# Reordering the seven block products in the gate-projection run, and spreading the output-gate preparation over its tail

A Trainium2 kernel in Tile, reviewed for correctness before it was run.

## The reference

~~~python
import math
import jax, jax.numpy as jnp
from jax import lax
import numpy as np
D_MODEL = 2048
BATCH = 1
SEQ = 512
DEPTH = 1
CHUNK = 64
N_META = 16
QB = 128
N_BUCKETS = 32
MAX_DISTANCE = 128
A_HEADS = 8
A_HEAD_DIM = 128
KV_RANK = 256
IDX_HEADS = 16
IDX_DIM = 64
TOPK_MAX = 256
B_HEADS = 8
B_QK_DIM = 64
B_V_DIM = 128
A_WIDTH = A_HEADS * A_HEAD_DIM
B_WIDTH = B_HEADS * B_V_DIM
IN_SIZES = (A_WIDTH, KV_RANK, A_WIDTH, IDX_HEADS * IDX_DIM, IDX_DIM, IDX_HEADS,
            2 * B_HEADS * B_QK_DIM, 2 * B_HEADS * B_QK_DIM, B_WIDTH, B_WIDTH,
            D_MODEL, D_MODEL)
IN_WIDTH = (3 * A_WIDTH + KV_RANK + IDX_HEADS * IDX_DIM + IDX_DIM + IDX_HEADS
            - A_WIDTH + 4 * B_HEADS * B_QK_DIM + 2 * B_WIDTH + 2 * D_MODEL)
EPS = 1e-6
kernel_name = "chunk_causal_dsa_diffattn_gated_hybrid"
def rms_norm(x, g):
    xf = x.astype(jnp.float32)
    y = xf * lax.rsqrt(jnp.mean(xf * xf, axis=-1, keepdims=True) + EPS)
    return (y * g.astype(jnp.float32)).astype(x.dtype)
def layer_norm(x, g, b):
    xf = x.astype(jnp.float32)
    mu = jnp.mean(xf, axis=-1, keepdims=True)
    var = jnp.mean(jnp.square(xf - mu), axis=-1, keepdims=True)
    y = (xf - mu) * lax.rsqrt(var + EPS)
    return (y * g.astype(jnp.float32) + b.astype(jnp.float32)).astype(x.dtype)
def chunk_id(pos):
    return jnp.where(pos < N_META, 0, 1 + (pos - N_META) // CHUNK)
def t5_bucket(rel):
    nb = N_BUCKETS // 2
    max_exact = nb // 2
    ret = jnp.where(rel > 0, nb, 0)
    n = jnp.abs(rel)
    nf = jnp.maximum(n, 1).astype(jnp.float32)
    large = max_exact + (jnp.log(nf / max_exact) / math.log(MAX_DISTANCE / max_exact)
                         * (nb - max_exact)).astype(jnp.int32)
    large = jnp.minimum(large, nb - 1)
    return ret + jnp.where(n < max_exact, n, large)
def hybrid_layer(h, layer, rel_bias, pre_w, w_in, kv_norm_w, w_uk, w_uv, ikn_w, ikn_b,
                 lam_p, subln_w, w_o_a, w_o_b, w_out, post_w):
    Bsz, T, _ = h.shape
    u = rms_norm(h, pre_w)
    proj = u @ w_in
    split_at = np.cumsum(np.array(IN_SIZES))[:-1].tolist()
    q_a, ckv, z_a, iq, ik, iw, q_b, k_b, v_b, z_b, g_a, g_b = jnp.split(proj, split_at, axis=-1)
    q_a = q_a.reshape(Bsz, T, A_HEADS, A_HEAD_DIM)
    ckv = rms_norm(ckv, kv_norm_w)
    iq = iq.reshape(Bsz, T, IDX_HEADS, IDX_DIM)
    ik = layer_norm(ik, ikn_w, ikn_b)
    iw = iw * (IDX_HEADS ** -0.5 * IDX_DIM ** -0.5)
    q_b = q_b.reshape(Bsz, T, B_HEADS, 2, B_QK_DIM)
    k_b = k_b.reshape(Bsz, T, B_HEADS, 2, B_QK_DIM)
    v_b = v_b.reshape(Bsz, T, B_HEADS, B_V_DIM)
    k1, k2 = k_b[..., 0, :], k_b[..., 1, :]
    lam_init = 0.8 - 0.6 * math.exp(-0.3 * layer)
    lp = lam_p.astype(jnp.float32)
    lam = jnp.exp(jnp.sum(lp[0] * lp[1])) - jnp.exp(jnp.sum(lp[2] * lp[3])) + lam_init
    bias_a = rel_bias[:, :A_HEADS]
    bias_b = rel_bias[:, A_HEADS:]
    kpos = jnp.arange(T)
    k_cid = chunk_id(kpos)
    n_blk = -(-T // QB)
    Tp = n_blk * QB
    q_pos = jnp.arange(Tp).reshape(n_blk, QB)
    topk = min(TOPK_MAX, T // 4)
    def to_blocks(a):
        a = jnp.pad(a, [(0, 0), (0, Tp - T)] + [(0, 0)] * (a.ndim - 2))
        return a.reshape((Bsz, n_blk, QB) + a.shape[2:]).swapaxes(0, 1)
    def from_blocks(a):
        return a.swapaxes(0, 1).reshape((Bsz, Tp) + a.shape[3:])[:, :T]
    a_scale = A_HEAD_DIM ** -0.5
    def dsa_block(args):
        q, bq, bw, qp = args
        qc = chunk_id(qp)
        s = jnp.einsum('bqhd,bsd->bqhs', bq, ik)
        score = jnp.einsum('bqhs,bqh->bqs', jax.nn.relu(s), bw).astype(jnp.float32)
        allowed = k_cid[None, :] <= qc[:, None]
        score = jnp.where(allowed[None], score, -jnp.inf)
        _, idx = lax.top_k(score, topk)
        valid = k_cid[idx] <= qc[None, :, None]
        sel = jax.vmap(lambda c, i: c[i])(ckv, idx)
        q_lat = jnp.einsum('bqhd,rhd->bqhr', q, w_uk)
        logits = jnp.einsum('bqhr,bqkr->bqhk', q_lat, sel).astype(jnp.float32) * a_scale
        bias = bias_a[t5_bucket(idx - qp[None, :, None])]
        logits = logits + jnp.swapaxes(bias, 2, 3).astype(jnp.float32)
        logits = jnp.where(valid[:, :, None, :], logits, -jnp.inf)
        p = jax.nn.softmax(logits, axis=-1).astype(sel.dtype)
        o_lat = jnp.einsum('bqhk,bqkr->bqhr', p, sel)
        o = jnp.einsum('bqhr,rhd->bqhd', o_lat, w_uv)
        return o.reshape(Bsz, QB, A_WIDTH)
    b_scale = B_QK_DIM ** -0.5
    def diff_block(args):
        q1, q2, qp = args
        qc = chunk_id(qp)
        allowed = (k_cid[None, :] <= qc[:, None])[None, None]
        bias = bias_b[t5_bucket(kpos[None, :] - qp[:, None])]
        bias = jnp.transpose(bias, (2, 0, 1))[None].astype(jnp.float32)
        def probs(q, k):
            l = jnp.einsum('bqhd,bshd->bhqs', q, k).astype(jnp.float32) * b_scale + bias
            return jax.nn.softmax(jnp.where(allowed, l, -jnp.inf), axis=-1)
        attn = probs(q1, k1) - lam * probs(q2, k2)
        return jnp.einsum('bhqs,bshd->bqhd', attn.astype(v_b.dtype), v_b)
    o_a = from_blocks(lax.map(dsa_block, (to_blocks(q_a), to_blocks(iq), to_blocks(iw), q_pos)))
    o_b = from_blocks(lax.map(diff_block, (to_blocks(q_b[..., 0, :]), to_blocks(q_b[..., 1, :]), q_pos)))
    o_b = (rms_norm(o_b, subln_w) * (1.0 - lam_init)).reshape(Bsz, T, B_WIDTH)
    y_a = (o_a * jax.nn.silu(z_a)) @ w_o_a
    y_b = (o_b * jax.nn.silu(z_b)) @ w_o_b
    mix = jax.nn.sigmoid(g_a) * y_a + jax.nn.sigmoid(g_b) * y_b
    out = mix @ w_out
    return h + rms_norm(out, post_w)
def setup_inputs(seed: int = 0) -> dict:
    key = jax.random.key(seed)
    ks = jax.random.split(key, 18)
    f32 = jnp.float32
    nrm = lambda k, shape, s: jax.random.normal(k, shape, f32) * s
    L = DEPTH
    return {
        "x": nrm(ks[0], (BATCH, SEQ, D_MODEL), 1.0),
        "meta_tokens": nrm(ks[1], (N_META, D_MODEL), 1.0),
        "rel_bias": nrm(ks[2], (N_BUCKETS, A_HEADS + B_HEADS), 0.5),
        "pre_norm_w": 1.0 + nrm(ks[3], (L, D_MODEL), 0.02),
        "w_in": nrm(ks[4], (L, D_MODEL, IN_WIDTH), D_MODEL ** -0.5),
        "kv_norm_w": 1.0 + nrm(ks[5], (L, KV_RANK), 0.02),
        "w_uk": nrm(ks[6], (L, KV_RANK, A_HEADS, A_HEAD_DIM), KV_RANK ** -0.5),
        "w_uv": nrm(ks[7], (L, KV_RANK, A_HEADS, A_HEAD_DIM), KV_RANK ** -0.5),
        "idx_k_norm_w": 1.0 + nrm(ks[8], (L, IDX_DIM), 0.02),
        "idx_k_norm_b": nrm(ks[9], (L, IDX_DIM), 0.02),
        "diff_lambda": nrm(ks[10], (L, 4, B_QK_DIM), 0.1),
        "diff_subln_w": 1.0 + nrm(ks[11], (L, B_V_DIM), 0.02),
        "w_o_a": nrm(ks[12], (L, A_WIDTH, D_MODEL), A_WIDTH ** -0.5),
        "w_o_b": nrm(ks[13], (L, B_WIDTH, D_MODEL), B_WIDTH ** -0.5),
        "w_out": nrm(ks[14], (L, D_MODEL, D_MODEL), D_MODEL ** -0.5),
        "post_norm_w": 1.0 + nrm(ks[15], (L, D_MODEL), 0.02),
    }
def reference(x, meta_tokens, rel_bias, pre_norm_w, w_in, kv_norm_w, w_uk, w_uv,
              idx_k_norm_w, idx_k_norm_b, diff_lambda, diff_subln_w, w_o_a, w_o_b,
              w_out, post_norm_w):
    Bsz = x.shape[0]
    meta = jnp.broadcast_to(meta_tokens[None].astype(x.dtype), (Bsz, N_META, x.shape[-1]))
    h = jnp.concatenate([meta, x], axis=1)
    for l in range(DEPTH):
        h = hybrid_layer(h, l, rel_bias, pre_norm_w[l], w_in[l], kv_norm_w[l], w_uk[l], w_uv[l],
                         idx_k_norm_w[l], idx_k_norm_b[l], diff_lambda[l], diff_subln_w[l],
                         w_o_a[l], w_o_b[l], w_out[l], post_norm_w[l])
    return h[:, N_META:]
_drawn_inputs = setup_inputs
def setup_inputs(seed=0):
    import zlib
    import numpy as np
    out = dict(_drawn_inputs(seed))
    spreads = {}
    factors = {'kv_norm_w': 8.0,
     'idx_k_norm_w': 4.185,
     'idx_k_norm_b': 4.735,
     'diff_subln_w': 3.893,
     'post_norm_w': 3.881}
    for name, (base, spread) in spreads.items():
        noise = np.random.default_rng([zlib.crc32(name.encode()), seed]).standard_normal(out[name].shape)
        drawn = base * np.exp(spread * noise) if base else spread * noise
        out[name] = __import__('jax').numpy.asarray(drawn.astype(out[name].dtype))
    for name, factor in factors.items():
        out[name] = (out[name] * factor).astype(out[name].dtype)
    return out
~~~

## The kernel before

This version passed the check below.

Parts that the change does not touch are left out, as marked.

~~~python
from contextlib import ExitStack
import numpy as np
import concourse.bass as bass
import concourse.tile as tile
from concourse import mybir
from concourse.masks import make_identity
from concourse import bass_isa
from concourse._compat import with_exitstack
F32 = mybir.dt.float32
F32R = mybir.dt.float32r
F16 = mybir.dt.float16
BF16 = mybir.dt.bfloat16
I32 = mybir.dt.int32
AF = mybir.ActivationFunctionType
ALU = mybir.AluOpType
AX = mybir.AxisListType
PSUM = bass.MemoryType.PSUM
P = 128
D = 2048
KT = D // P
NM = 16
SEQ = 512
T = NM + SEQ
TH = T // 2
NH = 8
NIH = 16
NB = SEQ // P
NKB = [NM + P * (b + 1) for b in range(NB)]
NLB = [max(n, 256) for n in NKB]
TOPK = min(256, T // 4)
EPS = 1e-6
LAM_INIT = 0.2
A_SCALE = 128.0 ** -0.5
B_SCALE = 0.125
IW_SCALE = 1.0 / 32.0
NF = 656
NEG = -1.0e30
TAKEN = -3.4e38
DENIED = -1.0e38
PAD = -2.0e38
OFF_QA, OFF_CKV, OFF_ZA, OFF_IQ, OFF_IK = 0, 1024, 1280, 2304, 3328
OFF_QB, OFF_KB, OFF_VB, OFF_ZB, OFF_GA, OFF_GB = 3408, 4432, 5456, 6480, 7504, 9552
TILES = ([("ckv", j, OFF_CKV + P * j) for j in range(2)] + [("ik", 0, OFF_IK)]
# ... lines 44 to 50 left out
NFIRST = 5
EXP1 = 2.0 ** 23
SFIELD, UFIELD = 203.0, 51.0
MBUF = 10
NDIRECT = 4
OUT_ORDER = (1, 2, 6, 7, 5, 3, 4)
TIDX = {(n, j): i - NFIRST for i, (n, j, _) in enumerate(TILES)}
# ... lines 58 to 60 left out
def layer_kernel(ctx, tc, xt_d, xn_d, cols_d, w0_d, wi_d, wkv_d, wo_d, wout_d, lam_d, post_d,
                 oh_d, rb_d, out_d):
    nc = tc.nc
    fscr = nc.dram_tensor("bias_by_distance", [NIH, NF], F32, kind="Internal")
    frep = nc.dram_tensor("bias_rows", [NIH, P, NF], F32, kind="Internal")
    HB = [P, 512]
    uscr = [nc.dram_tensor(f"u{k}_f32", HB, F32, kind="Internal").ap() for k in range(KT)]
    oscr = [nc.dram_tensor(f"o{i}_f32", HB, F32, kind="Internal").ap() for i in range(2 * NH)]
    gscr = [nc.dram_tensor(f"og{i}_f32", HB, F32, kind="Internal").ap() for i in range(2 * NH)]
    sscr = [[nc.dram_tensor(f"sg{a}_{c}", HB, F32, kind="Internal").ap() for c in range(KT)] for a in range(2)]
    tscr = [nc.dram_tensor(f"wout_t{i + 1}", [8, P, 1024], F32, kind="Internal").ap() for i in range(4)]
    msq = nc.dram_tensor("o_sumsq", [NH, 512], F32, kind="Internal").ap()
    zscr = nc.dram_tensor("o_sums", [NH, 512], F32, kind="Internal").ap()
    rsq = nc.dram_tensor("o_rstd", [NH, 512], F32, kind="Internal").ap()
    const = ctx.enter_context(tc.tile_pool(name="const", bufs=1))
    wpool = ctx.enter_context(tc.tile_pool(name="wpool", bufs=2))
    opool = ctx.enter_context(tc.tile_pool(name="opool", bufs=1))
    upool = ctx.enter_context(tc.tile_pool(name="upool", bufs=1))
    ps = ctx.enter_context(tc.tile_pool(name="ps", bufs=4, space=PSUM))
    ident = const.tile([P, P], F32, name="ident")
    make_identity(nc, ident)
    ones = const.tile([P, P], F32, name="ones")
    nc.vector.memset(ones, 1.0)
    eps = const.tile([P, 1], F32, name="eps")
    nc.vector.memset(eps, EPS)
    cols = const.tile([P, 21], F32, name="cols")
    nc.scalar.dma_start(cols, cols_d)
    gsub = const.tile([P, 1], F32, name="gsub")
    nc.vector.tensor_scalar(gsub, cols[:, 20:21], 1.0 - LAM_INIT, None, op0=ALU.mult)
    gs = const.tile([P, KT], F32, name="gs")
    few = const.tile([P, 16], F32, name="few")
# ... lines 92 to 98 left out
    def psum():
        return ps.tile([P, 512], F32, tag="a", name="acc")
    def squares(src, dst):
        junk = wpool.tile([P, 1024], BF16, tag="junk", name="junk", bufs=1)
# ... lines 103 to 105 left out
        j = junk[:, :n]
        if len(src.shape) == 3:
            j = j.rearrange("p (a b) -> p a b", a=src.shape[1])
        nc.scalar.activation(j, src, AF.Square, accum_out=dst)
    def over_rows(ssq):
        r = wpool.tile([P, 8], F32, tag="rows", name="rows", bufs=4)[:, :ssq.shape[1]]
        nc.gpsimd.partition_all_reduce(r, ssq, P, bass_isa.ReduceOp.max)
        return r
    def power_of_two(r, ex):
        e = wpool.tile([P, 2], F32, tag="exp", name="exp", bufs=3)
# ... lines 116 to 120 left out
        sc = wpool.tile([P, 2], I32, tag="scale", name="scale", bufs=6)
# ... lines 122 to 129 left out
    def convert(src, shape, slots=None):
        raw = (wpool if slots is None else state["rawpool"]).tile(shape, F32, tag="raw", name="raw", bufs=4 if slots is None else 2)
# ... lines 132 to 134 left out
        hi = wpool.tile(shape, F32R, tag="hi", name="hi", bufs=2)
        nc.scalar.copy(hi, raw)
        lo = wpool.tile(shape, F32R, tag="lo", name="lo", bufs=2)
        nc.vector.tensor_sub(lo, raw, f32(hi))
        return hi, lo
    def split_parts(raw, slots):
        parts = [pool.tile([P, 512], F32R, tag=tag, name="wt") for pool, tag in slots]
# ... lines 142 to 145 left out
    def split16(hi, lo, src, s):
        nc.scalar.activation(hi, src, AF.Copy, scale=s)
        nc.vector.scalar_tensor_tensor(lo, src, s, hi, op0=ALU.mult, op1=ALU.subtract)
    def raw_tile():
        state["raws"] += 1
        if state["raws"] % 3 == 0 and "rawx" in state:
            return state["rawx"].tile([P, 8, P], F32, tag="rawx", name="raw", bufs=2)
        return wpool.tile([P, 8, P], F32, tag="raw", name="raw", bufs=4)
    class Unit:
        def __init__(self, n, j):
            self.key, self.raw = (n, j), []
            self.ssq = wpool.tile([P, 2], F32, tag="ssq", name="ssq", bufs=4)
            for hf in range(2):
                self.raw.append(raw_tile())
                nc.sync.dma_start(self.raw[-1], wi_d[TIDX[n, j], :, 8 * hf:8 * hf + 8, :])
        def bound(self, hf):
# ... lines 162 to 164 left out
        def scale(self):
            self.s, self.un = power_of_two(self.rows, uex[self.key[0] == "qb"])
            self.hi = wpool.tile([P, KT, P], F16, tag="hi", name="hi", bufs=2)
            self.lo = wpool.tile([P, KT, P], F16, tag="lo", name="lo", bufs=2)
        def split(self, hf):
            k = slice(8 * hf, 8 * hf + 8)
            split16(self.hi[:, k], self.lo[:, k], self.raw[hf], self.s)
    units = {"todo": [], "now": [], "use": None}
    def advance(hf):
        q = units["now"]
# ... lines 175 to 178 left out
        if q:
            q[0].split(hf)
        if len(q) > 1:
            q[1].bound(hf)
        if hf == 0 and units["todo"]:
            q.append(Unit(*units["todo"].pop(0)))
        return units["use"]
    def first_units(todo):
        units["todo"] = list(todo)
        a = Unit(*units["todo"].pop(0))
        a.bound(0)
        a.bound(1)
        b = Unit(*units["todo"].pop(0))
        units["now"] = [a, b]
        a.scale()
# ... lines 194 to 203 left out
    def prefetch(n):
        q = state["stream"]
        while len(state["ready"]) < n and state["pos"] < len(q):
            e = q[state["pos"]]
            spare = state["spare"][e[2] % 2] if e[0] == "out" and e[2] % 4 >= 2 else None
            state["ready"].append((e[:3],) + convert(e[3], e[4], spare))
            state["pos"] += 1
    def weights(n, j, hf):
# ... lines 212 to 216 left out
    def wt_load(pool, tags):
# ... lines 218 to 220 left out
        for tag, (ci, di) in zip(tags, ((0, 0), (0, 1), (1, 0), (1, 1))):
            t.append(pool.tile(HB, F32, tag=tag, name="wt"))
            d = nc.sync.dma_start(t[-1], wout_d[ci, di, k, :, 512 * n:512 * n + 512])
            tc.keep_in_program_order(d)
        wt["loaded"].append((k, n, t))
    def wt_sums():
        k, n, (b11, b12, b21, b22) = wt["loaded"].pop(0)
# ... lines 228 to 269 left out
    lgp = lgs.enter_context(tc.tile_pool(name="lgp", bufs=2, space=PSUM))
    keep = attn.enter_context(tc.tile_pool(name="keep", bufs=1))
    SC = [keep.tile([P, NKB[b]], F32, name=f"sc{b}") for b in range(NB)]
    ckH = [keep.tile([P, T], F32R, name=f"ckh{r}") for r in range(2)]
    ckL = [keep.tile([P, T], F32R, name=f"ckl{r}") for r in range(2)]
    IKH = keep.tile([P, T], F32R, name="ikh")
    IKL = keep.tile([P, T], F32R, name="ikl")
    iwn = keep.tile([P, NB, NIH], F32, name="iwn")
    def lgt():
        return lgp.tile([P, 2, 512], F32, tag="lg", name="lg")
# ... lines 280 to 284 left out
    xp32 = xg.enter_context(tc.tile_pool(name="xp32", bufs=1, reuse_waits="tile"))
    xH = [xp32.tile([P, T], F32R, name=f"xh{k}") for k in range(KT)]
    xL = [xp32.tile([P, T], F32R, name=f"xl{k}") for k in range(KT)]
    prep = ExitStack()
    pp = prep.enter_context(tc.tile_pool(name="prep", bufs=1, reuse_waits="tile"))
    xT = [opool.tile([P, T], F32, tag=f"o{k}", name=f"x{k}") for k in range(KT)]
    def first_weights(kp, c0, c1):
        raw = wpool.tile([P, 2, 3 * P], F32, tag="raw", name="raw3", bufs=4)[:, :, :c1 - c0]
        hi = wpool.tile([P, 2, 3 * P], F32R, tag="hi", name="hi3", bufs=2)[:, :, :c1 - c0]
        lo = wpool.tile([P, 2, 3 * P], F32R, tag="lo", name="lo3", bufs=2)[:, :, :c1 - c0]
# ... lines 295 to 299 left out
    m8p = keep.tile([P, 8], F32, name="m8p")
    nc.vector.memset(m8p, 0.0)
    def wide_f32(k, name):
        return upool.tile([P, T], F32, tag=f"u{k}", name=name)
# ... lines 304 to 307 left out
    rstd = xp32.tile([P, T], F32, name="rstd")
# ... lines 309 to 311 left out
    for kp in range(KT // 2):
# ... lines 313 to 318 left out
        for k in (2 * kp, 2 * kp + 1):
            nc.scalar.activation(xH[k], xT[k], AF.Copy, scale=cols[:, k:k + 1])
            nc.vector.scalar_tensor_tensor(xL[k], xT[k], cols[:, k:k + 1], f32(xH[k]),
                                           op0=ALU.mult, op1=ALU.subtract)
        if kp + 1 < KT // 2:
            nxt = first_weights(kp + 1, 0, 3 * P)
        for k in range(max(0, 3 * kp - 1), min(KT, 3 * kp + 2)):
            if k < 2:
                nc.scalar.activation(sacc[k], xT[k], AF.Square)
            else:
                sq = pp.tile([P, T], F32, tag="sq", name="sq", bufs=3)
# ... lines 330 to 350 left out
    for r in range(2):
        c = wide_f32(12 + r, "ckv")
        nc.vector.tensor_mul(split2(c), halves(pc[r]), split2(rstd))
        ckv.append(c)
    nat = pp.tile([P, NB + 1, P], F32, name="nat")
    ikn = nat[:, :, :64]
    st = pp.tile([P, NB + 1], F32, name="st")
    stb = st.unsqueeze(2).to_broadcast([P, NB + 1, 64])
    sqc = pp.tile([P, T], F32, tag="sq", name="sqc", bufs=3)
    sqd = pp.tile([P, T], F32, tag="sq", name="sqd", bufs=3)
    rkv = wide_f32(10, "rkv")
    def side0():
# ... lines 363 to 371 left out
        nc.vector.tensor_scalar(st, st, 1.0 / 64, None, op0=ALU.mult)
        nc.vector.tensor_tensor(ikn, ikn, stb, ALU.subtract)
        sqi = pp.tile([P, T], F32, tag="sq", name="sqi", bufs=3)[:, :(NB + 1) * 64].rearrange("p (a b) -> p a b", b=64)
        nc.vector.tensor_mul(sqi, ikn, ikn)
# ... lines 376 to 408 left out
    def bias_rows():
# ... lines 410 to 412 left out
        fsb = pp.tile([NIH, NF], F32, name="fsb")
        nc.vector.tensor_copy(split2(fsb), pf[:NIH, :, :NF // 2])
        nc.scalar.dma_start(fscr.ap(), fsb)
    def u_scale():
        g2 = pp.tile([P, KT], F32, name="g2")
        gsum = pp.tile([P, 1], F32, name="gsum")
# ... lines 419 to 423 left out
    def normalise(k):
        (nc.vector if k % 5 == 0 else nc.gpsimd).tensor_mul(xT[k], xT[k], rstd)
        nc.scalar.dma_start(uscr[k], xT[k][:, NM:T])
        u = upool.tile([P, 2, T], F16, tag=f"u{k}", name=f"u{k}")
# ... lines 428 to 432 left out
    for kp in range(KT // 2):
        hi, lo = nxt.pop(0)
        if kp + 2 < KT // 2:
            nxt.append(first_weights(kp + 2, 3 * P, 5 * P))
        for k in (2 * kp, 2 * kp + 1):
            for j in range(2):
# ... lines 439 to 451 left out
    ldot = pp.tile([P, 2], F32, name="ldot")
# ... lines 453 to 460 left out
    def stack64(psrc, scale, qpool, tag, bufs):
        q1 = qpool.tile([P, 512], F32R, tag=tag, name="q1", bufs=bufs)
        q2 = qpool.tile([P, 512], F32R, tag=tag, name="q2", bufs=bufs)
# ... lines 464 to 466 left out
        nc.vector.scalar_tensor_tensor(q1[64:], psrc[:64], a, f32(q1[:64]),
                                       op0=ALU.mult, op1=ALU.subtract)
        nc.vector.scalar_tensor_tensor(q2[:64], psrc[64:], b, f32(q2[64:]),
                                       op0=ALU.mult, op1=ALU.subtract)
        return q1, q2
    def mm2(out, st_, mH, mL):
# ... lines 473 to 475 left out
    ip = idx.enter_context(tc.tile_pool(name="idx", bufs=1, reuse_waits="tile"))
    def scores(q, h):
# ... lines 478 to 484 left out
        for t in range(2):
            s = slice(TH * t, TH * t + TH)
            mm2(lg3[:, t, :TH], q[:, 3 * P:], IKH[:, s], IKL[:, s])
        srcs.append(halves(lg3))
        for b in range(NB):
            r = ip.tile([P, T], F32, tag="relu", name="relu", bufs=3)
# ... lines 491 to 497 left out
    BIAS_ORDER = list(range(NH, NIH)) + list(range(NH))
    pend = []
    NORMAL, KN = [2, 1, 2, 1, 2, 1, 2, 1, 1, 1, 1, 1], list(range(KT))
# ... lines 501 to 522 left out
    state["rawx"] = rawx.enter_context(tc.tile_pool(name="rawx", bufs=1, reuse_waits="tile", side="right"))
    units["now"].append(Unit(*units["todo"].pop(0)))
    lg1 = attn.enter_context(tc.tile_pool(name="lg1", bufs=4, reuse_waits="tile", space=PSUM))
    def bank1():
        return lg1.tile([P, 512], F32, tag="s", name="s")
    ap_ = attn.enter_context(tc.tile_pool(name="attn", bufs=1, reuse_waits="tile"))
    def topk_ops():
        for b in range(NB):
            n = NKB[b]
            yield lambda b=b, n=n: nc.vector.memset(SC[b][:64, n - 64:n], DENIED)
            full, rest = divmod(TOPK, 8)
            for r in range(full + (rest > 0)):
                def rnd(b=b, r=r):
                    m8 = ap_.tile([P, 8], F32, tag="mx", name="m8", bufs=MXB)
# ... lines 537 to 541 left out
                yield rnd
            yield lambda b=b: nc.vector.tensor_scalar(SC[b], SC[b], -3.0e38, NEG, op0=ALU.is_gt, op1=ALU.mult)
    nc.vector.memset(m8p, PAD)
    topk = topk_ops()
    MXB = 3
    TK = [4, 3, 3, 3, 3, 3] + [2, 1, 2, 1, 2, 1] * 6 + [1, 1, 1, 0, 0, 0]
# ... lines 548 to 553 left out
    Z1 = ap_.tile([P, NH * NB], F32, name="Z1")
    PH = ap_.tile([P, 11, P], F32R, name="PH")
    PL = ap_.tile([P, 11, P], F32R, name="PL")
    MS = ap_.tile([80, 512], F32R, name="MS")
    VS = [ap_.tile([80, P], F32R, name=f"VS{i}") for i in range(4)]
    for z_ in (PH[:, 0, :], PL[:, 0, :], MS, *VS):
        nc.gpsimd.memset(f32(z_), 0.0)
    KT_SLOTS = [slice(2, 6), slice(6, 9), slice(9, 11), slice(0, 2)]
# ... lines 562 to 565 left out
    def bias_tile(h):
        g = ap_.tile([P, T], F32, tag="G", name="G", bufs=2)
# ... lines 568 to 570 left out
    def softmax(srcs, bias, dst, mx, z):
        at = 0
        for i, x in enumerate(srcs):
# ... lines 574 to 576 left out
            at += n
        nc.scalar.activation(dst, dst, AF.Exp, bias=mx[:, len(srcs) - 1:len(srcs)], scale=-1.0, accum_out=z)
    def p_tiles():
        return [ap_.tile([P, NKB[b]], F32, tag=f"pr{b}", name=f"pr{b}") for b in range(NB)]
    def pv_steps(pr, VH, VL, VM, done):
        def tpose(out, b, s):
            nc.tensor.transpose(out, pr[b][:, s], ident)
        def tr():
# ... lines 585 to 587 left out
            for g in groups:
                pt = psum()
                for i, (kt, b) in enumerate(g):
                    tpose(pt[:, i * P:(i + 1) * P], b, slice(NM + kt * P, NM + (kt + 1) * P))
                src = pt[:, :len(g) * P]
                s = slice(at, at + len(g))
                nc.scalar.copy(PH[:, s, :].rearrange("p a b -> p (a b)"), src)
                nc.vector.tensor_sub(PL[:, s, :].rearrange("p a b -> p (a b)"), src,
                                     f32(PH[:, s, :]).rearrange("p a b -> p (a b)"))
                at += len(g)
            pt = bank1()
            for b in range(NB):
# ... lines 600 to 612 left out
    def b_attend(h, q, kk, vt):
# ... lines 614 to 616 left out
        def vprep():
# ... lines 618 to 621 left out
            vh = ap_.tile([P, 4, P], F32R, tag="v", name="vh", bufs=4)
            vl = ap_.tile([P, 4, P], F32R, tag="v", name="vl", bufs=4)
# ... lines 624 to 628 left out
        def blk(b):
            mx = ap_.tile([P, 8], F32, tag="mx", name="mx", bufs=MXB)
            z = ap_.tile([P, 2], F32, tag="z", name="z", bufs=3)
# ... lines 632 to 634 left out
            dst = [pr[b], ap_.tile([P, T], F32, tag="p2", name="p2", bufs=4)[:, :n]]
            for m in range(2):
                qs = slice(b * P, (b + 1) * P)
                src = []
                for s in [slice(0, NLB[b])] if b < 3 else [slice(0, TH), slice(TH, T)]:
                    lg = bank1()
                    nc.tensor.matmul(lg[:, :s.stop - s.start], q[m][:, qs], kk[m][:, s], start=True, stop=False)
                    nc.tensor.matmul(lg[:, :s.stop - s.start], q[2 + m][:, qs], kk[2][:, s], start=False, stop=True)
                    src.append(lg[:, :n if b < 3 else TH])
                softmax(src, gb, dst[m], mx[:, 2 * m:2 * m + 2], z[:, 0:1] if m else zs)
            nc.vector.reciprocal(z[:, 1:2], z[:, 0:1])
            nc.vector.tensor_scalar(z[:, 1:2], z[:, 1:2], zs, nlam, op0=ALU.mult, op1=ALU.mult)
            nc.vector.scalar_tensor_tensor(dst[0], dst[1], z[:, 1:2], dst[0], op0=ALU.mult, op1=ALU.add)
        def done(o):
            ob = opool.tile(HB, F32, tag=f"o{h % 2}", name="ob")
            nc.scalar.copy(ob, o)
            nc.sync.dma_start(oscr[NH + h], ob)
            sq = opool.tile(HB, F32, tag=f"o{2 + h % 2}", name="sqo")
# ... lines 653 to 655 left out
            row = opool.tile(HB, F32, tag=f"o{4 + h % 2}", name="row")
            nc.scalar.copy(row[:1], pm[:1])
            nc.sync.dma_start(msq[h:h + 1], row[:1])
        def vsel(key):
            return lambda kt: Vn[key][:, kt, :]
        return ([vprep] + [lambda b=b: blk(b) for b in range(NB)]
                + pv_steps(pr, vsel("h"), vsel("l"), lambda: VS[h % 4], done))
    QZ = [[ap_.tile([P, 512], F32R, name=f"qz{x}{m}") for m in range(2)] for x in range(2)]
    for x in range(2):
# ... lines 665 to 672 left out
    def kstack(acc, un):
        kh = [ap_.tile([P, T], F32R, tag="kk", name="kh", bufs=6) for _ in range(2)]
        kl = ap_.tile([P, T], F32R, tag="kk", name="kl", bufs=6)
        for t in range(2):
            s = slice(TH * t, TH * t + TH)
            for m in range(2):
                hs = slice(64 * m, 64 * m + 64)
                nc.scalar.activation(kh[m][hs, s], acc[t][hs, :TH], AF.Copy, scale=un[hs])
                nc.vector.scalar_tensor_tensor(kl[hs, s], acc[t][hs, :TH], un[hs], f32(kh[m][hs, s]),
                                               op0=ALU.mult, op1=ALU.subtract)
        for m in range(2):
            hs, os_ = slice(64 * m, 64 * m + 64), slice(64 - 64 * m, 128 - 64 * m)
# ... lines 685 to 687 left out
    def small_weights(j):
        for i, n in enumerate(("wuk", "wuv")):
            raw = opool.tile([P, 2, 256], F32, tag=f"o{14 + i}", name="raw2")
            nc.sync.dma_start(raw, wkv_d[j, :, i])
            hi, lo = [ap_.tile([P, 2, 256], F32R, tag=n + x, name=n + x) for x in "hl"]
# ... lines 693 to 695 left out
    def a_keys(j):
        hi, lo = small.pop(("wuk", j))
        ks = []
        for i in range(2):
            kh = ap_.tile([P, T], F32R, tag="kk", name="kah", bufs=6)
            kl = ap_.tile([P, T], F32R, tag="kk", name="kal", bufs=6)
            for t in range(2):
# ... lines 703 to 708 left out
                nc.vector.tensor_sub(kl[:, s], acc[:, :TH], f32(kh[:, s]))
            ks.append((kh, kl))
        return ks
    def a_values(j):
        hi, lo = small.pop(("wuv", j))
        vs = [[ap_.tile([P, 4, P], F32R, tag="v", name="va", bufs=4) for _ in range(2)] for _ in range(2)]
# ... lines 715 to 729 left out
    def a_attend(h, q, kk, v):
# ... lines 731 to 734 left out
        def blk(b):
            mx = ap_.tile([P, 8], F32, tag="mx", name="mx", bufs=MXB)
            n = NKB[b]
            gm = ap_.tile([P, T], F32, tag="p2", name="gm", bufs=4)
# ... lines 739 to 742 left out
            for s in [slice(0, NLB[b])] if b < 3 else [slice(0, TH), slice(TH, T)]:
                lg = bank1()
                mm3(lg[:, :s.stop - s.start], qh[:, qs], ql[:, qs], kh[:, s], kl[:, s], True, True)
                src.append(lg[:, :n if b < 3 else TH])
            z = mx[:, 2:3]
            softmax(src, gm[:, :n], e, mx[:, 0:2], z)
            nc.vector.reciprocal(z, z)
            nc.scalar.activation(e, e, AF.Copy, scale=z)
        def done(o):
            ob = opool.tile(HB, F32, tag=f"o{h % 2}", name="ob")
            nc.scalar.copy(ob, o)
            nc.sync.dma_start(oscr[h], ob)
        return ([lambda b=b: blk(b) for b in (2, 3, 1, 0)]
                + pv_steps(pr, lambda kt: v[0][:, kt, :], lambda kt: v[1][:, kt, :],
                           lambda: VS[h % 4], done))
    pending = []
    def step(n=1):
# ... lines 760 to 764 left out
    for h in range(NH):
        for acc, un in proj_q("qb", h):
            step(2 if len(pending) == 7 else 1)
            between()
        q = qstack(acc, un, h)
# ... lines 770 to 781 left out
        vt = ap_.tile([P, T], F32, tag="vt", name="vt", bufs=1)
        for t in range(2):
            nc.scalar.activation(vt[:, t * TH:(t + 1) * TH], acc[t][:, :TH], AF.Copy, scale=un)
        step(len(pending))
        pending = b_attend(h, q, kk, vt)
    TS = {}
    def t_prep(k, ua, ub, t0, t1):
# ... lines 789 to 797 left out
        for i, t in ((0, t0), (2, t1)):
            hl = opool.tile([P, 2, 512], F16, tag=f"o{2 * k + i // 2}", name="tu")
# ... lines 800 to 803 left out
    def t_stage(k):
        o = [opool.tile(HB, F32, tag=f"o{x}", name="ts") for x in ([], [14, 15], [12, 13, 14, 15])[(k < 7) + (k < 6)]]
        return o + [ap_.tile([P, T], F32, tag="p2", name="ts", bufs=4)[:, :512] for _ in range(4 - len(o))]
    run_topk(1000)
    def put_sums():
        pt = psum()
        nc.tensor.transpose(pt[:NH * NB, :P], Z1, ident)
        zt = ap_.tile([NH * NB, P], F32, name="zt")
        nc.scalar.copy(zt, pt[:NH * NB, :P])
        nc.sync.dma_start(zscr.rearrange("h (b p) -> (h b) p", p=P), zt)
    for h in range(NH):
        if h % 2 == 0:
            ks = a_keys(h // 2)
        step(len(pending) - 2)
        for acc, un in proj_q("qa", h):
            step()
        una = wpool.tile([P, 1], F32, tag="una", name="una", bufs=2)
        nc.vector.tensor_scalar(una, un, A_SCALE, None, op0=ALU.mult)
        qh = ap_.tile([P, 512], F32R, tag="q", name="qh", bufs=4)
        ql = ap_.tile([P, 512], F32R, tag="q", name="ql", bufs=4)
        nc.scalar.activation(qh, acc, AF.Copy, scale=una)
        nc.vector.scalar_tensor_tensor(ql, acc, una, f32(qh), op0=ALU.mult, op1=ALU.subtract)
        if h % 2 == 0:
            vs = a_values(h // 2)
# ... lines 828 to 832 left out
        if h < NH - 1:
            t_prep(h + 1, *t_stage(h + 1))
    step(len(pending) - 2)
    early = []
    for h in range(2):
        for acc, un in proj_q("za", h):
            step()
        early.append((acc, un))
    attn.close()
    ps2 = ctx.enter_context(tc.tile_pool(name="ps2", bufs=4, reuse_waits="tile", space=PSUM))
    FACT = {1: ("A11", "B11"), 2: ("A12", "B21"), 3: ("S4", "B22"), 4: ("A22", "T4"),
            5: ("S1", "T1"), 6: ("S2", "T2"), 7: ("S3", "T3")}
    cnt = {"bank": 0, "conv": 0}
    def bank():
        pp_, tag = ((ps2, "b"), (ps, "a"))[cnt["bank"] % 2]
        cnt["bank"] += 1
        return pp_.tile([P, 512], F32, tag=tag, name="acc")
    class Pair:
        CHAIN = {1: "x", 6: "x", 7: "x", 4: "x", 5: "z", 3: "z", 2: "y"}
# ... lines 852 to 854 left out
        def fetch(self):
            self.r = self.load()
            self.ssq = wpool.tile([P, 4], F32, tag="ssq4", name="ssq", bufs=3)
# ... lines 858 to 863 left out
        def q(self, nm):
            self.v[nm] = self.pool().tile([P, 256], F32, tag="q", name=f"q{nm}", bufs=5)
# ... lines 866 to 882 left out
            if i == 1:
                self.con.early()
            if i in (1, 5, 6):
                nc.scalar.copy(self.q(i), acc)
            elif i == 2:
                self.con.tiles()
                nc.vector.tensor_add(self.con.r[0][:, :256], acc, v[1])
            elif i == 7:
                nc.vector.tensor_add(self.con.r[1][:, 256:], acc, v[5])
            elif i == 3:
                nc.vector.tensor_add(self.con.r[0][:, 256:], acc, v[6])
                r = self.con.r[0]
                nc.scalar.activation(r, r, self.con.func, scale=self.un)
                self.con.end(0)
            elif i == 4:
                r = self.con.r[1]
                nc.scalar.activation(r[:, 256:], r[:, 256:], self.con.func, scale=self.un)
                nc.scalar.activation(r[:, :256], acc, self.con.func, scale=self.un)
                self.con.end(1)
    QUADS = ("A11", "A21", "A12", "A22")
    FIRST, ORDER = (1, 2, 5, 6, 3, 7), (1, 5, 0, 6, 2, 3, 7)
    WT_AT = (58, 76, 94, 112)
    class Run:
        def __init__(self, pairs, ahead=3):
            self.pairs, self.ahead = pairs, ahead
            self.todo = [(0, i) for i in FIRST]
            for x in range(1, len(pairs)):
                self.todo += [(x, i) if i else (x - 1, 4) for i in ORDER]
            self.todo.append((len(pairs) - 1, 4))
            self.begin = {x: self.todo.index((x, 1)) for x in range(len(pairs))}
            self.at = {}
            for x in range(len(pairs)):
                b = self.begin[x]
                if x >= 2:
                    self.at.setdefault(self.begin[x - 1] - 2, []).append(pairs[x].fetch)
                if x >= 1:
                    for y in range(4):
                        self.at.setdefault(b - 8 + y, []).append(lambda x=x, y=y: pairs[x].bound(y))
                    self.at.setdefault(b - 4, []).append(pairs[x].scale)
        def prep(self, n):
            if n < len(self.todo):
                PREP[self.todo[n][1]](self.pairs[self.todo[n][0]])
        def run(self, hooks=None):
            for n in range(-2, 0):
                for f in self.at.get(n, ()):
                    f()
            for n, (x, i) in enumerate(self.todo):
                for f in self.at.get(n, ()):
                    f()
                self.prep(n + self.ahead)
                for f in (hooks or {}).get(n - len(self.todo), ()):
                    f()
                if n in WT_AT:
                    wt_load(ogpool, [f"og{12 + y}" for y in range(4)])
                if n - 5 in WT_AT:
                    wt_sums()
                self.pairs[x].mm(i)
    ogpool = ctx.enter_context(tc.tile_pool(name="ogpool", bufs=1, reuse_waits="tile"))
    state["ogpool"] = ogpool
    zg = ExitStack()
    zp = zg.enter_context(tc.tile_pool(name="zp", bufs=1, reuse_waits="tile"))
    def wide(nm, bufs=5):
        return zp.tile(HB, F32, tag="r", name=nm, bufs=bufs)
    rv, zv = [zp.tile([P, 32], F32, name=n) for n in ("rv", "zv")]
# ... lines 947 to 953 left out
    def load_o(i):
        o = [ogpool.tile(HB, F32, tag=f"og{4 * (i % 2) + x}", name="o") for x in range(1 + i // NH)]
# ... lines 956 to 960 left out
    ogq = zp.tile([P, 2 * NH], F32, name="ogq")
# ... lines 962 to 973 left out
        return uH[kk][:, NM + c:NM + c + 256], uL[kk][:, NM + c:NM + c + 256]
    def direct(nm):
        def prep(pr):
            pr.w[nm] = [zp.tile([P, 8, P], F16, tag=x, name=x, bufs=5) for x in ("wh", "wl")]
            split16(*pr.w[nm], pr.r[nm], pr.s)
        return prep
    def summed(nm, eng, x, op, y, tag):
        def prep(pr):
            t = zp.tile([P, 8, P], F32, tag=tag, name=nm)
            eng.tensor_tensor(t, pr.r[x], pr.r[y], op)
            pr.r[nm] = t
        return prep
    def chain(*fs):
        def prep(pr):
            for f in fs:
                f(pr)
        return prep
    PREP = {1: direct("A11"), 2: direct("A12"), 4: direct("A22"),
            5: chain(summed("S1", nc.vector, "A21", ALU.add, "A22", "s1"), direct("S1")),
            6: chain(summed("S2", nc.vector, "S1", ALU.subtract, "A11", "s2"), direct("S2")),
            7: chain(summed("S3", nc.vector, "A11", ALU.subtract, "A21", "s34"), direct("S3")),
            3: chain(summed("S4", nc.vector, "A12", ALU.subtract, "S2", "s34"), direct("S4"))}
    def u_loader(n, c0):
        def load():
            r = {}
            for nm, c, hf in (("A11", c0, 0), ("A21", c0 + 1, 0), ("A12", c0, 1), ("A22", c0 + 1, 1)):
                r[nm] = zp.tile([P, 8, P], F32, tag="a22", name="raw", bufs=3) if nm == "A22" else \
                    raw_tile()
                nc.sync.dma_start(r[nm], wi_d[TIDX[n, c], :, 8 * hf:8 * hf + 8, :])
            return r
        return load
    class Gate:
        def __init__(self, func, end, begin=None):
            self.func, self.begin, self.end = func, begin, lambda x: end(x, self)
        def early(self):
            if self.begin is not None:
                self.o = self.begin()
        def tiles(self):
            self.r = wide("r0"), wide("r1")
    pairs = []
    for i in list(range(NDIRECT, NH, 2)) + list(range(NH, 2 * NH, 2)):
        def end(x, d, i=i):
            gate_o(i + x, d.o[x], d.r[x])
        n, c0 = ("za", i) if i < NH else ("zb", i - NH)
        pairs.append(Pair(lambda: zp, u_loader(n, c0), Gate(AF.Silu, end, lambda i=i: [load_o(i), load_o(i + 1)])))
    for c in range(0, KT, 2):
        for ab, n in enumerate(("ga", "gb")):
            def end(x, d, c=c, ab=ab):
                nc.scalar.dma_start(sscr[ab][c + x], d.r[x])
            pairs.append(Pair(lambda: zp, u_loader(n, c), Gate(AF.Sigmoid, end)))
    zg_run = Run(pairs)
    def gate_direct(h):
        o = load_o(h)
# ... lines 1027 to 1030 left out
    for h in range(2, NDIRECT):
        for hf, (acc, un) in enumerate(proj_q("za", h)):
            if h == 2:
                pairs[hf].fetch()
                gate_direct(hf)
            elif hf == 0:
                for y in range(4):
                    pairs[0].bound(y)
            else:
                pairs[0].scale()
                for n in range(zg_run.ahead):
                    zg_run.prep(n)
        early.append((acc, un))
    for h in range(2, NDIRECT):
        gate_direct(h)
# ... lines 1046 to 1048 left out
    OG, OGS = {}, {}
    def og_scale():
        for ab in range(2):
            s, un = power_of_two(over_rows(ogq[:, ab * NH:ab * NH + NH]), ex0)
# ... lines 1053 to 1055 left out
    def early_og(x0, x1):
        for x in range(x0, x1, 2):
            g = zp.tile([P, 2, 512], F32, tag="a22", name="og2", bufs=3)
            for y in range(2):
                i = x + y
                nc.sync.dma_start(g[:, y], gscr[i])
                hl = ogs[i][0].tile([P, 2, 512], F16, tag=ogs[i][1], name="og")
                split16(hl[:, 0], hl[:, 1], g[:, y], OGS[i // NH][0])
                OG[i] = (hl[:, 0], hl[:, 1])
    wo_todo = [(c, ab) for c in range(KT) for ab in range(2)]
    wo_now = []
    def wo_load():
        if wo_todo:
            c, ab = wo_todo.pop(0)
            raw = wpool.tile([P, 8, P], F32, tag="raw", name="raw", bufs=4)
            nc.sync.dma_start(raw, wo_d[ab, c])
            ssq = wpool.tile([P, 2], F32, tag="ssq", name="ssq", bufs=4)[:, :1]
            wo_now.append([(c, ab), raw, ssq, None])
    def wo_bound(x):
        if len(wo_now) > x:
            squares(wo_now[x][1], wo_now[x][2])
            wo_now[x][2] = over_rows(wo_now[x][2])
    def wo_split(x):
        if len(wo_now) > x:
            (c, ab), raw, ssq, _ = wo_now[x]
            s, un = power_of_two(ssq, OGS[ab][1])
            hl = [wpool.tile([P, 8, P], F16, tag=x, name=x, bufs=2) for x in ("hi", "lo")]
            split16(*hl, raw, s)
            wo_now[x][3] = hl + [un]
    def wo_start():
        for _ in range(3):
            wo_load()
        wo_bound(0)
        wo_bound(1)
        wo_split(0)
    zg_run.run(hooks={-30: [og_scale], -5: [lambda: early_og(0, 8)], -3: [wo_start, lambda: early_og(8, 16)]})
    zg.close()
    rawx.close()
    xpool = ctx.enter_context(tc.tile_pool(name="xpool", bufs=1, reuse_waits="tile"))
    mp = ctx.enter_context(tc.tile_pool(name="mp", bufs=1, reuse_waits="tile"))
    xp = [(xpool, f"x{k}") for k in range(KT)]
    yg = ExitStack()
    yp = yg.enter_context(tc.tile_pool(name="yp", bufs=1, reuse_waits="tile"))
    def load_sg(c):
        t = []
        for ab in range(2):
            t.append(yp.tile(HB, F32, tag="sg", name="sg", bufs=6))
            nc.sync.dma_start(t[ab], sscr[ab][c])
        return t
    mixf = [None] * KT
    SM = {}
    MO = {}
    mtodo = [(i, k) for i in OUT_ORDER for k in range(8)]
    def mix_sums(k):
        lo, hi = mixf[k], mixf[k + 8]
        a11, a21, a12, a22 = lo[:, :256], lo[:, 256:], hi[:, :256], hi[:, 256:]
        sa, sb = [e[0].tile([P, 512], F32, tag=e[1], name="sm") for e in (xp[k], xp[8 + k])]
        s1, s2, s3, s4 = sa[:, :256], sa[:, 256:], sb[:, :256], sb[:, 256:]
        nc.vector.tensor_sub(s1, a22, a21)
        nc.vector.tensor_sub(s3, a11, a21)
        nc.vector.scalar_tensor_tensor(s2, s1, -1.0, a11, op0=ALU.mult, op1=ALU.subtract)
        nc.vector.scalar_tensor_tensor(s4, a12, -1.0, s2, op0=ALU.mult, op1=ALU.subtract)
        for i, x in ((2, a12), (3, s4), (4, a22), (5, s1), (6, s2), (7, s3)):
            SM[i, k] = x
    def mix_prep(n):
        for _ in range(min(n, len(mtodo))):
            i, k = mtodo.pop(0)
            x = mixf[k][:, :256] if i == 1 else SM[i, k]
            m = mp.tile([P, 2, 256], F32R, tag="m", name="m", bufs=MBUF)
# ... lines 1125 to 1128 left out
    for c in range(KT):
        sg = sgs.pop(0)
        if c + 2 < KT:
            sgs.append(load_sg(c + 2))
        if c in (1, 4, 7, 10):
            wt_load(yp, [f"w{x}" for x in range(4)])
        for ab in range(2):
            key, _, _, (hi, lo, un) = wo_now.pop(0)
            assert key == (c, ab)
            wo_load()
            wo_split(0)
            wo_bound(1)
            if not wo_now:
                state.update(pos=0, ready=[], stream=ystream)
# ... lines 1143 to 1147 left out
        mixf[c] = uk[c][0].tile([P, 512], F32, tag=uk[c][1], name="mix")
# ... lines 1149 to 1156 left out
    fin = ctx.enter_context(tc.tile_pool(name="fin", bufs=1, reuse_waits="tile"))
    post = fin.tile([P, D], F32, name="post")
    state["spare"], state["rawpool"] = [ogs[8:12], ogs[12:]], fin
    ss = fin.tile([P, NB, 4], F32, name="ss")
    rs = fin.tile([P, NB], F32, name="rs")
    xb = {}
    C = {}
    def f32_slot(e):
        return e[0].tile([P, 512], F32, tag=e[1], name="f")
# ... lines 1166 to 1170 left out
    def square(c, b, n):
        junk = fin.tile([P, 512], F32, tag="junk", name="junk", bufs=1)
# ... lines 1173 to 1191 left out
    V = {}
    def last_two(i, t, b, n0, accs):
        c = []
        for n in range(2):
            v = V["u2" if i == 3 else "u3", t, n]
            nc.vector.tensor_add(v, accs[t][n], v)
            square(v, b, n0 + n)
            c.append(v)
        r = rs[:, b:b + 1]
        nc.vector.tensor_reduce(r, ss[:, b, :], AX.X, ALU.add)
# ... lines 1202 to 1237 left out
    for x, i in enumerate(OUT_ORDER):
        pool, tag = (ps, "a") if x % 2 else (ps2, "b")
        accs = [[pool.tile([P, 512], F32, tag=tag, name="acc") for _ in range(2)] for _ in range(2)]
# ... lines 1241 to 1266 left out
_INS = ["xt", "xn", "cols", "w0", "wi", "wkv", "wo", "wout", "lam", "post", "oh", "rb"]
_OUTS = [((SEQ, D), "float32")]
def _layout(inp):
# ... lines 1270 to 1275 left out
    o["cols"] = np.concatenate([
        a["pre_norm_w"][0].reshape(KT, P).T,
        a["kv_norm_w"][0].reshape(2, P).T,
        np.tile(a["idx_k_norm_w"][0], 2)[:, None],
        np.tile(a["idx_k_norm_b"][0], 2)[:, None],
        a["diff_subln_w"][0][:, None]], axis=1)
    w = a["w_in"][0]
    wi = np.empty((len(TILES) - NFIRST, P, KT, P), f)
    for i, (n, _, c0) in enumerate(TILES[NFIRST:]):
        blk = w[:, c0:c0 + P]
# ... lines 1286 to 1299 left out
def kernel(**inputs):
# ... lines 1301 to 1307 left out
    for name in _INS:
        arr = np.ascontiguousarray(laid[name])
        arrays[f"in_{name}_dram"] = arr
        args.append(nc.dram_tensor(f"in_{name}_dram", arr.shape, _mybir.dt.from_np(arr.dtype),
                                   kind="ExternalInput").ap())
    for i, (shape, dtype) in enumerate(_OUTS):
        dt = _mybir.dt.from_np(np.dtype(dtype))
        args.append(nc.dram_tensor(f"out_{i}_dram", shape, dt, kind="ExternalOutput").ap())
# ... lines 1316 to 1320 left out
~~~

## The change

The gate projections multiply each pair of weight blocks in seven products that share three PSUM accumulation chains. The new order puts products 7 and 4 of one pair among the products of the next, so an accumulating product no longer follows closely on the copy of its own bank. The difference S3 is formed together with S4, in a buffer of its own, so the raw blocks A11 and A21 are released as early as before. The loading and splitting of the gated attention outputs, and the start of the next weight stream, are spread over the last thirty or so products instead of coming in two bursts.

~~~diff
--- before.py
+++ after.py
@@ -899,17 +899,17 @@
                 nc.scalar.activation(r[:, 256:], r[:, 256:], self.con.func, scale=self.un)
                 nc.scalar.activation(r[:, :256], acc, self.con.func, scale=self.un)
                 self.con.end(1)
     QUADS = ("A11", "A21", "A12", "A22")
-    FIRST, ORDER = (1, 2, 5, 6, 3, 7), (1, 5, 0, 6, 2, 3, 7)
+    FIRST, ORDER = (1, 2, 5, 6, 3), (1, 0, 5, 2, 6, -1, 3)
     WT_AT = (58, 76, 94, 112)
     class Run:
         def __init__(self, pairs, ahead=3):
             self.pairs, self.ahead = pairs, ahead
             self.todo = [(0, i) for i in FIRST]
             for x in range(1, len(pairs)):
-                self.todo += [(x, i) if i else (x - 1, 4) for i in ORDER]
-            self.todo.append((len(pairs) - 1, 4))
+                self.todo += [(x, i) if i > 0 else (x - 1, 4 if i else 7) for i in ORDER]
+            self.todo += [(len(pairs) - 1, i) for i in (7, 4)]
             self.begin = {x: self.todo.index((x, 1)) for x in range(len(pairs))}
             self.at = {}
             for x in range(len(pairs)):
                 b = self.begin[x]
@@ -920,9 +920,12 @@
                         self.at.setdefault(b - 8 + y, []).append(lambda x=x, y=y: pairs[x].bound(y))
                     self.at.setdefault(b - 4, []).append(pairs[x].scale)
         def prep(self, n):
             if n < len(self.todo):
-                PREP[self.todo[n][1]](self.pairs[self.todo[n][0]])
+                x, i = self.todo[n]
+                PREP[i](self.pairs[x])
+                if i == 3:
+                    PREP["S3"](self.pairs[x])
         def run(self, hooks=None):
             for n in range(-2, 0):
                 for f in self.at.get(n, ()):
                     f()
@@ -990,10 +993,10 @@
         return prep
     PREP = {1: direct("A11"), 2: direct("A12"), 4: direct("A22"),
             5: chain(summed("S1", nc.vector, "A21", ALU.add, "A22", "s1"), direct("S1")),
             6: chain(summed("S2", nc.vector, "S1", ALU.subtract, "A11", "s2"), direct("S2")),
-            7: chain(summed("S3", nc.vector, "A11", ALU.subtract, "A21", "s34"), direct("S3")),
-            3: chain(summed("S4", nc.vector, "A12", ALU.subtract, "S2", "s34"), direct("S4"))}
+            "S3": summed("S3", nc.vector, "A11", ALU.subtract, "A21", "s3"), 7: direct("S3"),
+            3: chain(summed("S4", nc.vector, "A12", ALU.subtract, "S2", "s4"), direct("S4"))}
     def u_loader(n, c0):
         def load():
             r = {}
             for nm, c, hf in (("A11", c0, 0), ("A21", c0 + 1, 0), ("A12", c0, 1), ("A22", c0 + 1, 1)):
@@ -1081,15 +1084,12 @@
             s, un = power_of_two(ssq, OGS[ab][1])
             hl = [wpool.tile([P, 8, P], F16, tag=x, name=x, bufs=2) for x in ("hi", "lo")]
             split16(*hl, raw, s)
             wo_now[x][3] = hl + [un]
-    def wo_start():
+    def wo_loads():
         for _ in range(3):
             wo_load()
-        wo_bound(0)
-        wo_bound(1)
-        wo_split(0)
-    zg_run.run(hooks={-30: [og_scale], -5: [lambda: early_og(0, 8)], -3: [wo_start, lambda: early_og(8, 16)]})
+    zg_run.run(hooks={-34: [og_scale], **{-30 + 2 * x: [lambda x=x: early_og(x, x + 2)] for x in range(0, 14, 2)}, -7: [lambda: early_og(14, 16), wo_loads], -5: [lambda: wo_bound(0)], -4: [lambda: wo_bound(1)], -2: [lambda: wo_split(0)]})
     zg.close()
     rawx.close()
     xpool = ctx.enter_context(tc.tile_pool(name="xpool", bufs=1, reuse_waits="tile"))
     mp = ctx.enter_context(tc.tile_pool(name="mp", bufs=1, reuse_waits="tile"))
~~~

## The check

The check is the build for the chip, then a run in the instruction-level simulator with its race detector on. The run must end, and the outputs must be finite and agree with the reference within bounds. The ways it can end:

A. it passes
B. a data race: two accesses to the same memory (SBUF, PSUM or DRAM) that nothing orders, a PSUM bank conflict among them
C. a semaphore race: a wait that different increments can meet, or an increment or clear that is not ordered with a wait and can change what the wait sees
D. deadlock or hang: instructions wait on each other for ever, whether the build finds the cycle, the simulator stops, or the run times out
E. NaN or inf turns up in an output or on the way
F. wrong values: finite, but they differ from the reference by more than the check allows
G. a read of memory that was never written or still holds another tile's data, or an access out of bounds
H. the build refuses the kernel: no space, an operand or instruction that the hardware rules do not allow, or a check of the builder such as low-precision accumulation
I. the chip stops the program with an error

## The review, before the run

**Product order.** `CHAIN` puts 1, 6, 7, 4 on x, 5 and 3 on z, and 2 on y. With b = begin[x], pair x now runs 1 at b, 5 at b+2, 2 at b+3, 6 at b+4, 3 at b+6, 7 at b+8 and 4 at b+12. Every chain keeps its order. `v[1]`, `v[5]` and `v[6]` are written before 2, 7 and 3 read them. The list still has 5 + 21·7 + 2 = 154 entries for 22 pairs.

**PSUM.** Each pair takes three banks, alternating between two pools of four. The x bank now lives 13 steps, but about two banks per pool are live at once. Safe.

**SBUF slots in the run.**
- `q`: at most three of five live.
- `r`: at most three of five.
- `wh`/`wl`: four of five with `ahead=3`.
- `s3`: written at b+3, read at b+5, rewritten at b+10.
- Raw blocks: last read at b+3, as before; the fetch for x+2 is at b+5.
- `a22`: lives from b-9 to b+9, three of three. The `early_og` tile at step 124 waits for product 4's preparation of pair 17 at step 126. That preparation does not need it, so there is no cycle.
- `og4`: its load waits for the previous pair's product 4, as before.

**Tail hooks.** The hook keys do not collide, and `early_og` covers 0 to 15. `og_scale` at step 120 comes after the last gated output, near step 45. The third `wo_load` at 147 waits for a raw slot that pair 21 releases at 148, which is harmless.

**Space.** Splitting `s34` into `s3` and `s4` adds 4 KiB per partition. Adding up the visible pools gives about 206 KiB of the roughly 208 KiB that the Trainium skill's SBUF page leaves usable. It probably fits, but hidden tiles leave some doubt.

**Negative-step hooks: least trust.** `Run.__init__` registers the weight bounds of pair x at `b - 8 + y`. The old `FIRST` had six entries, so begin[1] was 6 and pair 1's bounds fell at -2, -1, 0, 1. The unchanged loop `for n in range(-2, 0):` covered the first two.

`FIRST` now has five entries, so begin[1] is 5 and the keys are -3, -2, -1, 0. Nothing visits -3: the prologue starts at -2 and the main loop at 0. `pairs[1].bound(0)` is therefore never called.

No visible code makes up for it. The code before the run calls `fetch` on both pairs, but `bound` and `scale` only on `pairs[0]`.

The body of `Pair.bound` is hidden. `QUADS`, the `[P, 4]` tile `ssq` and the matching `Unit` code imply that `bound(y)` writes one column by `squares(..., accum_out=...)`, and that the last bound passes the whole tile to `over_rows`. Column 0, the A11 bound, then has no writer for pair 1. At step 0, `partition_all_reduce(r, ssq, P, ...)` reads all four columns.

If the `ssq4` slot is fresh, the column is memory that was never written, which the simulator holds as NaN. If it is pair 0's old slot, the column still belongs to that tile and the read is refused. A NaN that got past this would enter `power_of_two`. Pairs from 2 on have all their bound keys at 4 or later and are unaffected.

**Races and semaphores.** All ordering is Tile's. The diff adds no manual semaphore or untracked access.

**Numerics.** The sums and accumulation order are the same. Only the missing bound matters.

The main uncertainty is whether the unwritten column is reported as the read itself or as the NaN it yields.

Chances: A 5%, B 1%, C 1%, D 4%, E 29%, F 3%, G 48%, H 8%, I 1%.

Forecast: G.

## The result

The version read memory that it had not written, or went out of bounds.

~~~text
RuntimeError: Attempt to read data for sbuf tensor ssq_8270 (id: 1238) accessed memory that's partially uninitialized
~~~

## The repair

A later version passed the same check. Against the failing version:

~~~diff
--- before.py
+++ after.py
@@ -920,19 +920,19 @@
                         self.at.setdefault(b - 8 + y, []).append(lambda x=x, y=y: pairs[x].bound(y))
                     self.at.setdefault(b - 4, []).append(pairs[x].scale)
         def prep(self, n):
             if n < len(self.todo):
                 x, i = self.todo[n]
                 PREP[i](self.pairs[x])
                 if i == 3:
                     PREP["S3"](self.pairs[x])
         def run(self, hooks=None):
-            for n in range(-2, 0):
+            for n in range(-3, 0):
                 for f in self.at.get(n, ()):
                     f()
             for n, (x, i) in enumerate(self.todo):
                 for f in self.at.get(n, ()):
                     f()
                 self.prep(n + self.ahead)
                 for f in (hooks or {}).get(n - len(self.todo), ()):
                     f()
                 if n in WT_AT:
~~~

## Why

**The lines.** `Run.__init__` registers the weight bounds of every pair after the first by position: `self.at.setdefault(b - 8 + y, []).append(lambda x=x, y=y: pairs[x].bound(y))`, with `b = self.begin[x]`. `run` serves the negative positions in a prologue, `for n in range(-2, 0):`, and the rest in the loop over `self.todo`. The change shortened `FIRST` from `(1, 2, 5, 6, 3, 7)` to `(1, 2, 5, 6, 3)` and left the prologue as it was.

**The arithmetic.** `self.todo` begins with the entries of `FIRST` for pair 0, and the first entry of `ORDER` is 1. So `begin[1]` is the length of `FIRST`.

- Before: `begin[1]` = 6, and pair 1's bounds had keys -2, -1, 0 and 1. The prologue served -2 and -1, the main loop 0 and 1.
- After: `begin[1]` = 5, and the keys are -3, -2, -1 and 0. The key -3 stays in `self.at` and is never looked up. A missed dictionary key raises nothing.

The lost call is `pairs[1].bound(0)`. The printed code ahead of the run fetches both first pairs with `pairs[hf].fetch()`, but calls `bound` and `scale` only for `pairs[0]`. Pair 2 begins at 12, so its bounds' keys start at 4; later pairs are further in.

**How the message comes about.** `fetch` allocates a four-column tile, `wpool.tile([P, 4], F32, tag="ssq4", name="ssq", bufs=3)`. With one of four bounds missing, three columns are written and one is not. The reduction across partitions then reads the tile, and the simulator reports `ssq_8270` as "partially uninitialized". The bodies of `bound` and `scale` are left out. That each bound fills one column, and that the whole tile goes to `over_rows`, is inferred from `over_rows`, `QUADS` and the four columns.

**The repair.** One line changes: `for n in range(-3, 0):`. The smallest key for a bound is 5 - 8 = -3, the smallest for `scale` is 5 - 4 = 1, and the smallest for `fetch` is `begin[1] - 2` = 3. The wider range therefore reaches every registered call, and `pairs[1].bound(0)` runs on a block that `fetch` has already loaded. This is a cure: the missing value is computed, where a memset of the tile would only have hidden its absence.

The other lines of the repair's diff are context. The new `ORDER`, the separate `s3` and `s4` tiles and the spread-out hooks stand in the passing version as they stood in the failing one, so none of them causes a failure of this check. The bound is still a literal; `range(min(self.at), 0)` would follow the table whatever the length of `FIRST` (not run).

**Not settled.** Several tiles are named `ssq`: those of `Unit`, of `wo_load` and of `Pair`. The message alone does not say which one `ssq_8270` is. The repair ties it to `Pair`, since that line affects nothing else. Whether the failing read is issued by the last `bound` at position 0 or by `scale` at position 1 is not shown.

## On a chip

By the code, the fault would be there on a chip too: the column for pair 1's A11 block would hold whatever bytes lay there, and the scale derived from that tile is applied to the blocks split into F16. Stale bytes could make the scale too large or too small, or happen to do no harm; no chip run is shown, and the lines that combine the columns are left out.

## The review in hindsight

The review was right about the cause and the letter. The deciding step was to recompute `begin[1]` from the new length of `FIRST`, list the four keys that `b - 8 + y` yields, and hold them against the unchanged `range(-2, 0)`. It then closed the escape by noting that the visible code before the run calls `bound` only on `pairs[0]`, and it checked that pairs from 2 on have bound keys of 4 or more.

It gave E 29 per cent because the unwritten column could have surfaced as a NaN; the tool stopped at the read itself. Its 8 per cent for H rested on a tight SBUF total with hidden tiles, and the repaired version passed with the same buffers.

## What to carry to other kernels

When a schedule is a table keyed by position, recompute the smallest and largest key after any change to the sequence, and check that the loops serving the table visit both. The line that breaks may lie outside the change: here a shorter opening list moved one key past the start of a literal range. A dictionary of callbacks drops an unvisited key without an error, so compare the number of calls registered with the number run, or derive the range from the table.
